# A change to a kernel

A Trainium2 kernel in raw Bass. Each change is traced through the code before it is run; then its result is given, and at the end why.

## The inputs

From the reference program:

~~~python
D_MODEL = 1024
BATCH = 1
SEQ = 256
DEPTH = 2
N_HEADS = 16
HEAD_DIM = D_MODEL // N_HEADS
ROPE_THETA = 10000.0
N_MIXERS = 2
DN_ALPHA = (2 * DEPTH) ** 0.25
DN_BETA = (8 * DEPTH) ** -0.25
LN_EPS = 1e-5
NEG = -1e30
FORCE = 1e9
NSA_KV_GROUPS = 4
NSA_HPG = N_HEADS // NSA_KV_GROUPS
NSA_KV_DIM = NSA_KV_GROUPS * HEAD_DIM
NSA_CMP_LEN = 32
NSA_CMP_STRIDE = 16
NSA_CMP_HIDDEN = 256
NSA_SEL_BLOCK = 64
NSA_SEL_TOPN = 16
NSA_WINDOW = 512
NSA_QB = 64
NSA_IN_DIM = D_MODEL + 6 * NSA_KV_DIM + 3 * N_HEADS
MOBA_BLOCK = 256
MOBA_TOPK = 3
MOBA_QB = 16
MOBA_IN_DIM = 3 * D_MODEL
N_EXPERTS = 16
N_GROUPS = 4
EXPERTS_PER_GROUP = N_EXPERTS // N_GROUPS
TOP_K = 2
D_EXPERT = 512
N_NSA_LAYERS = (DEPTH + 1) // 2
N_MOBA_LAYERS = DEPTH // 2
kernel_name = 'nsa_moba_interleaved_grouped_moe_deepnorm'
~~~

The reference program's inputs, by name, type and shape:

~~~text
x: float32 [1, 256, 1024]
nsa_w_in: float32 [1, 1024, 2608]
nsa_w_out: float32 [1, 1024, 1024]
nsa_cmp_k_w1: float32 [1, 2048, 256]
nsa_cmp_k_w2: float32 [1, 256, 64]
nsa_cmp_v_w1: float32 [1, 2048, 256]
nsa_cmp_v_w2: float32 [1, 256, 64]
nsa_cmp_k_pos: float32 [1, 32, 64]
nsa_cmp_v_pos: float32 [1, 32, 64]
moba_w_in: float32 [1, 1024, 3072]
moba_w_out: float32 [1, 1024, 1024]
router_w: float32 [1024, 16]
router_bias: float32 [16]
moe_w_gate: float32 [2, 16, 1024, 512]
moe_w_up: float32 [2, 16, 1024, 512]
moe_w_down: float32 [2, 16, 512, 1024]
ln_g: float32 [2, 2, 1024]
ln_b: float32 [2, 2, 1024]
~~~

## The kernel

This version passes the check below. Parts that the changes do not touch are left out, as marked.

~~~python
from collections import namedtuple
from contextlib import ExitStack
import numpy as np
import concourse.bass as bass
from concourse import mybir
F32 = mybir.dt.float32
F32R = mybir.dt.float32r
BF16 = mybir.dt.bfloat16
I32 = mybir.dt.int32
ALU = mybir.AluOpType
ACT = mybir.ActivationFunctionType
AX = mybir.AxisListType
P = 128
D, S = 1024, 256
T = S // P
KJ = D // P
H, DH = 16, 64
G, HPG = 4, 4
UNIT = 512
# ... lines 20 to 25 left out
E, EG = 16, 4
# ... lines 27 to 31 left out
WBUF = 3
# ... lines 33 to 77 left out
def build(nc, x, consts, w_in0, w_out0, cmp_kw1, cmp_kw2, cmp_vw1, cmp_vw2, cmp_kpos, cmp_vpos,
          w_in1, w_out1, router_w, router_b, w_gate, w_up, w_down, ln_g, ln_b, ln_cols, out):
    ctx = ExitStack()
    with ctx:
        def sb(name, shape, dt=F32):
            return ctx.enter_context(nc.sbuf_tensor(name, shape, dt))
        def sb_twice(name, shape):
            with nc.sbuf_tensor(name + "_r", shape, F32R) as rounded:
                pass
            return sb(name, shape), rounded
        def sem(name):
            return ctx.enter_context(nc.semaphore(name))
        slot_r = []
        for n in range(SLOT):
            with ExitStack() as room:
                if n:
                    room.enter_context(nc.sbuf_tensor(f"below_slot{n}", [P, n, KJ * UNIT], F32))
                slot_r.append(room.enter_context(nc.sbuf_tensor(f"slot{n}_r", [P, KJ * UNIT], F32R)))
        ring = sb("ring", [P, SLOT, KJ * UNIT])
        wh = sb("wh", [P, WBUF, UNIT], F32R)
        wl = sb("wl", [P, WBUF, UNIT], F32R)
        cst = sb("cst", [P, NCONST])
        X = sb("X", [P, T, D])
        xh = sb("xh", [P, KJ, S], F32R)
        xl = sb("xl", [P, KJ, S], F32R)
        R2, R2r = sb_twice("R2", [P, T * D])
        R3, R3r = sb_twice("R3", [P, T * D])
        R4, R4r = sb_twice("R4", [P, T * D])
        R56, R56r = sb_twice("R56", [P, 6 * D])
# ... lines 107 to 110 left out
        identb = sb("identb", [P, P], BF16)
        causalb = sb("causalb", [P, P], BF16)
        cmaskb = sb("cmaskb", [P, T, CS], BF16)
        over = sb("over", [1, 2], I32)
        ps = ctx.enter_context(nc.psum_tensor("ps", [P, 8, 512], F32))
# ... lines 116 to 120 left out
        def tiny(n):
            used[0] += n
            assert used[0] <= 832
# ... lines 124 to 134 stand in the diff
        stage = [R6[:, n * UNIT:(n + 1) * UNIT] for n in range(2)]
        rope_b = [R6[:, (2 + n) * UNIT:(3 + n) * UNIT] for n in range(2)]
        P0 = R5[:, 2048:2560]
# ... lines 138 to 140 left out
        lnw = R5[:, 0:2 * D].rearrange("p (w c) -> p w c", w=2)
        stat_kv = [R5[:, n * 1024:(n + 1) * 1024].rearrange("p (m g n) -> p m g n", m=CL // 2, g=G) for n in range(2)]
        raw = R2[:, :].rearrange("p (a g u c) -> p a g u c", a=T, g=2 * G, u=2)
# ... lines 144 to 160 left out
        Y_BANK, LOGITS = [4, 5, 6, 5], [4, 7]
# ... lines 162 to 171 left out
        mv = tiny(T * 2).rearrange("p (a s) -> p a s", a=T)
        ve = tiny(T)
        half = tiny(T)
        rstd = tiny(T)
# ... lines 176 to 194 left out
        x_in = [sem(f"x_in{a}") for a in range(T)]
        ident_in, c_in, s_in = sem("ident_in"), sem("c_in"), sem("s_in")
        landed = [[sem(f"landed{s}_{h}") for h in range(2)] for s in range(SLOT + 1)]
# ... lines 198 to 204 stand in the diff
        LS = namedtuple("LS", "xt xh xt_sb proj rope_mul roped copied tr tr_copied s_done mx exp coef scaled "
                              "pt pt_sb pv ot_sb mix ln_in")
        L = LS(*(sem(n) for n in LS._fields))
        base = [LS(*[0] * len(LS._fields)),
                LS(xt=4, xh=4, xt_sb=4, proj=11, rope_mul=8, roped=8, copied=7, tr=8, tr_copied=8, s_done=16, mx=16, exp=16,
                   coef=16, scaled=16, pt=16, pt_sb=16, pv=16, ot_sb=8, mix=4, ln_in=32)]
        gates_t, gates_t_sb = sem("gates_t"), sem("gates_t_sb")
        kcvc_t, stat_done, gelu, hg_t, hgt_sb, w2_done, kc_rope, kc_add, kct, kct_sb, v_blocks = (
            sem(n) for n in "kcvc_t stat_done gelu hg_t hgt_sb w2_done kc_rope kc_add kct kct_sb v_blocks".split())
        c_scored, c_less, c_exp, c_scaled, c_t, c_t_sb = (sem(f"cmp_{n}") for n in "scored less exp scaled t t_sb".split())
        LN = namedtuple("LN", "stats rstd x_ready")
        N = LN(*(sem(f"ln_{n}") for n in LN._fields))
        def ready(k, t, w):
            return 2 * (k * T + t) + w + 1
        RT = namedtuple("RT", "scaled stats y_sb grw xt xt_sb logits fixed score sel pos hot table over xp xl ln_in")
        R = RT(*(sem(f"route_{n}") for n in RT._fields))
        rbase = [RT(*[0] * len(RT._fields)), RT(scaled=1, stats=4, y_sb=4, grw=1, xt=4, xt_sb=4, logits=T, fixed=T, score=T, sel=T, pos=T, hot=1, table=1, over=1,
# ... lines 222 to 228 stand in the diff
        ROPED = [8, 8]
        LAST = [11, 12]
        U0 = [0, 7]
        OUT = [5, 6, 13, 14]
        STREAM = ([("unit", 0), ("unit", 1), ("unit", 2), ("cmp", 0), ("cmp", 1), ("unit", 3), ("unit", 4), ("unit", 5),
                   ("unit", 6)] + [("moe", n) for n in range(6 * PAIRS)] + [("unit", u) for u in range(7, 15)]
                  + [("moe", 6 * PAIRS + n) for n in range(6 * PAIRS)])
        AT = {what: c for c, what in enumerate(STREAM)}
# ... lines 237 to 251 left out
        SLOT_OF, BEFORE = places_of_stream()
        in_halves = lambda what: what[0] != "moe" or what[1] % (6 * PAIRS) >= LASTROUND or what[1] % (6 * PAIRS) in EARLY
        def in_slot(what):
            n = SLOT_OF[AT[what]]
            return ring[:, n] if n < SLOT else extra
        def landing(what, h):
            c = AT[what]
            n = sum(1 for b in range(c + 1) if SLOT_OF[b] == SLOT_OF[c] and (h == 0 or in_halves(STREAM[b])))
            return landed[SLOT_OF[c]][h], 16 * n
# ... lines 261 to 298 left out
            return (P1[m // 2 % 2] if t else P0).rearrange("p (a b k) -> p a b k", a=2, b=2)
        def heads_of(l, m):
            u = m // T
# ... lines 302 to 307 stand in the diff
            def unit_src(u):
                if u < 5:
                    return w_in0[:, NSA_COLS[u]:NSA_COLS[u] + UNIT]
                if u < 7:
                    return w_out0[:, (u - 5) * UNIT:(u - 4) * UNIT]
                if u < 13:
                    return w_in1[:, (u - 7) * UNIT:(u - 6) * UNIT]
                return w_out1[:, (u - 13) * UNIT:(u - 12) * UNIT]
            def slot_free(what):
                if BEFORE[AT[what]]:
                    wait_consumed(sp, BEFORE[AT[what]])
                elif SLOT_OF[AT[what]] == SLOT:
                    l = what[1] // (6 * PAIRS)
                    sp.wait_ge(L.mix, base[l].mix + 2 * T)
            def load_unit(u, h0=0, h1=2):
                what = ("unit", u)
                slot_free(what)
                for h in range(h0, h1):
                    sp.dma_start(in_slot(what).rearrange("p (j n) -> p j n", j=KJ)[:, 4 * h:4 * h + 4],
                                 unit_src(u).rearrange("(j p) n -> p j n", p=P)[:, 4 * h:4 * h + 4]
                                 ).then_inc(landing(what, h)[0], 16)
# ... lines 329 to 359 left out
            def load_ln(k, signal):
                l, s = k // 2, k % 2
                sp.dma_start(lnw[:, 0], ln_g[l, s:s + 1].to_broadcast([P, D])).then_inc(signal, 16)
                sp.dma_start(lnw[:, 1], ln_b[l, s:s + 1].to_broadcast([P, D])).then_inc(signal, 16)
            def spare_rounds(rd, l):
                with sp.Fori(0, ROUNDS - 1) as rho:
                    with sp.Fori(0, PAIRS) as i:
                        experts = [sp.snap(2 * i), sp.snap(2 * i + 1)]
                        sp.wait_ge(rd.gathered, sp.snap(2 * i + 2 * PAIRS * rho + 1))
                        for k in range(3):
                            for e in range(2):
                                sp.dma_start(ring[:, 2 * k + e], expert_src(l, experts[e], k)).then_inc(rd.w, 16)
                    sp.wait_ge(rd.comb, 2 * T * PAIRS * (rho + 1))
# ... lines 373 to 381 stand in the diff
                sp.dma_start(posT[:, s], pos_).then_inc(s_in, 16)
            sp.dma_start(wgt[:, :, :], w_in0[:, 2560:2608].rearrange("(j p) n -> p j n", p=P)).then_inc(s_in, 16)
            sp.dma_start(rw[:, :, :], router_w.rearrange("(j p) n -> p j n", p=P)).then_inc(s_in, 16)
            sp.dma_start(lncol, ln_cols.rearrange("p (l w j) -> p l w j", l=2, w=2)).then_inc(s_in, 16)
            sp.dma_start(rb, router_b.to_broadcast([P, E])).then_inc(s_in, 16)
            load_unit(1)
            load_unit(2)
# ... lines 389 to 392 left out
            for l in range(2):
                B, C = base[l], rbase[l]
                ahead = SLOT - 2
                if l:
                    for u in range(7, 15):
                        load_unit(u)
                for n in range(ahead):
                    load_expert(6 * PAIRS * l + n)
                sp.wait_ge(L.pt, B.pt + ITEMS[l])
# ... lines 402 to 414 stand in the diff
                    sp.wait_ge(main.comb, 2 * T * PAIRS * (l + 1))
                    spare_rounds(spare[l], l)
            for a in range(T):
                sp.wait_ge(N.x_ready, ready(3, a, 1))
                sp.dma_start(out[a * P:(a + 1) * P, :], X[:, a]).then_inc(out_done, 16)
            sp.wait_ge(out_done, 16 * T)
        def bc(ap, axis, n):
            ap = ap.unsqueeze(axis)
            shape = list(ap.shape)
            shape[axis] = n
            return ap.to_broadcast(shape)
        V = [R4[:, 0:D].rearrange("p (a c) -> p a c", a=T), R4[:, :].rearrange("p (a c) -> p a c", a=T)]
        kT = R3[:, :].rearrange("p (j t) -> p j t", t=S)
        @block.tensor
        def _(pe):
            mm, tp = nc.tensor.matmul, nc.tensor.transpose
            def transpose_tile(a, signal, bank, wait):
                for w in range(2):
                    wait(w)
                    for jj in range(4):
# ... lines 435 to 440 stand in the diff
                if n >= 4:
                    if ropes(l, n - 3):
# ... lines 443 to 445 left out
                for j in range(KJ):
                    c = chunk(U0[l] + i, j)
                    pe.wait_ge(w_lo, c + 1)
                    for a in range(T):
                        to, tok = ps[:, (n + a) % 4, :], slice(a * P, (a + 1) * P)
# ... lines 451 to 457 left out
            def project_first(l):
                B = base[l]
                for a in range(T):
                    for j in range(KJ):
# ... lines 462 to 465 left out
                        to, tok = ps[:, a, :], slice(a * P, (a + 1) * P)
                        mm(to, xh[:, j, tok], FIRST_HI[l][j], start=(j == 0), stop=False)
                        mm(to, xh[:, j, tok], first_lo_at(l, j), start=False, stop=False)
# ... lines 469 to 475 stand in the diff
                               (lambda w: pe.wait_ge(N.x_ready, ready(1, a, w))))
            def transpose_roped(l, r):
                B = base[l]
# ... lines 479 to 481 left out
                elif l == 0:
# ... lines 483 to 488 left out
            def scores(l, m):
                B = base[l]
# ... lines 491 to 498 left out
                to = [ps[:, 2 * t + a, 0:2 * n].rearrange("p (b k) -> p b k", b=2) for a in range(2)]
# ... lines 500 to 512 left out
            def transpose_probs(l, m):
                B = base[l]
# ... lines 515 to 524 left out
            def times_v(l, m):
                B = base[l]
# ... lines 527 to 538 left out
                if l == 0 and t:
                    pe.wait_ge(c_t_sb, 1)
                    rows = slice(32 * (u % 4), 32 * (u % 4) + 32)
                    last = mm(out_of(0, u, 0), vblk[rows, u // 4, :], PTc[rows, u // 4, :], start=False, stop=True,
                              skip_group_check=True)
                last.then_inc(L.pv, 1)
            def compressed_scores():
                pe.wait_ge(kct_sb, 1)
                pe.wait_ge(v_blocks, 1)
                for a in range(2):
                    mm(ps[:, 6 + a, 0:T * P], identb[:, :], bc(cmaskb[:, :, :], 2, H // 2), start=True, stop=False,
                       skip_group_check=True)
# ... lines 551 to 565 left out
            def attention(l):
                n = ITEMS[l]
                for m in range(n + 3):
# ... lines 569 to 580 left out
                    if l == 0 and m == 3:
                        compressed_probs_transposed()
                    if m >= 3:
# ... lines 584 to 597 stand in the diff
                mm(ps[:, bank, :], const("alphai"), X[:, a, w * UNIT:(w + 1) * UNIT],
                   start=True, stop=stop, skip_group_check=True)
            def transpose_y(l, a, w):
                n = 2 * a + w
                pe.wait_ge(R.y_sb, rbase[l].y_sb + n + 1)
                for jj in range(4):
                    last = tp(ps[:, Y_BANK[n], jj * P:(jj + 1) * P], Y[:, a, (4 * w + jj) * P:(4 * w + jj + 1) * P], ident)
                last.then_inc(R.xt, 1)
            def logits(l, a, w):
                pe.wait_ge(R.xt_sb, rbase[l].xt_sb + (2 if a == 0 else 3 + w))
                if a == 0 and w == 0:
                    pe.wait_ge(R.grw, rbase[l].grw + 1)
# ... lines 610 to 616 left out
            def count_before(a):
                before, ones = const("before"), const("ones")
                to = ps[:, LOGITS[a], 3 * E:4 * E]
# ... lines 620 to 624 left out
                for b in range(T):
                    last = mm(ps[0:1, 7, 4 * E:5 * E], ones[:, 0:1], sel[:, b], start=False, stop=(b == T - 1),
                              skip_group_check=True)
# ... lines 628 to 690 left out
            def experts(l):
# ... lines 692 to 745 left out
            def spare_round(rd, rho):
                with pe.Fori(0, PAIRS) as i:
# ... lines 748 to 758 left out
                    pe.wait_ge(rd.h, n1)
                    transpose_hidden(rd)
                    pe.wait_ge(rd.gsum, n1)
# ... lines 762 to 771 stand in the diff
                    pe.wait_ge(L.copied, B.copied + 2)
                    for w in range(2):
                        for g in range(G):
                            for a in range(T):
                                blk = raw[:, a, G * w + g].rearrange("p u c -> p (u c)")
                                last = tp(ps[:, 4 + 2 * w + g // 2, (g % 2) * S + a * P:(g % 2) * S + (a + 1) * P], blk, ident)
# ... lines 778 to 866 left out
                most = pe.value_load(over[0:1, 0:1], min_val=0, max_val=S)
# ... lines 868 to 871 left out
        def _(act):
            copy = nc.scalar.copy
# ... lines 874 to 879 left out
            def tr_copy(l, r):
                B = base[l]
# ... lines 882 to 890 left out
                copy(dst, ps[:, 4 + r % 2, 0:n * P].rearrange("p (b t) -> p b t", b=n)).then_inc(L.tr_copied, 1)
            def copy_rows(rd, xe, bank, js, n):
                copy(xe[:, js.start:js.stop, 0:n], ps[:, bank, :].rearrange("p (j c) -> p j c", c=n)).then_inc(rd.xa, 1)
# ... lines 894 to 897 left out
            def experts(l):
                rd, g0 = main, DUOS * l
                for part in (1, 3):
                    act.wait_ge(rd.gathered, 4 * g0 + part + 1)
# ... lines 902 to 907 stand in the diff
                    act.wait_ge(rd.y0, n + 1)
                    scale_y(rd, 0)
                    act.wait_ge(rd.y, n + 1)
                    scale_y(rd, 1)
                    if i // 2 + 1 < DUOS:
# ... lines 913 to 918 stand in the diff
                    act.wait_ge(rd.gathered, 2 * n1)
                    copy_rows(rd, XeT[0], 3, range(4, 8), 2 * SLOTS)
                    act.wait_ge(rd.gate_done, n1)
# ... lines 922 to 924 left out
                    scale_y(rd, 0)
                    act.wait_ge(rd.y, n1)
# ... lines 927 to 946 stand in the diff
                x_hi(1)
                if l == 0:
                    for i in range(1, 5):
                        for j in range(KJ):
                            split_hi(i, j)
                            if i == 1 and j in (1, 3):
                                n = j // 2
                                act.wait_ge(L.proj, B.proj + n + 1)
                                copy(raw[:, n], bc(ps[:, n, :].rearrange("p (g c) -> p g c", g=2 * G), 2, 2)).then_inc(L.copied, 1)
# ... lines 956 to 999 left out
                for m in range(n):
# ... lines 1001 to 1006 left out
                    for a in range(2):
                        for b in range(2):
                            last = nc.scalar.activation(probs(m)[:, a, b], ps[:, 2 * (m % T) + a, b * k:(b + 1) * k], ACT.Exp,
# ... lines 1010 to 1015 stand in the diff
                def rows_copy(a, w):
                    if (a, w) == (1, 1):
                        act.wait_ge(L.mix, B.mix + 4)
                    else:
                        act.wait_ge(R.stats, C.stats + 2 * a + w + 1)
                    copy(Y[:, a, w * UNIT:(w + 1) * UNIT], ps[:, 2 * a + w, :]).then_inc(R.y_sb, 1)
                def rows_transposed(a, w):
                    n = 2 * a + w
                    act.wait_ge(R.xt, C.xt + n + 1)
                    copy(yT[:, 4 * w:4 * w + 4, a * P:(a + 1) * P], ps[:, Y_BANK[n], :].rearrange("p (j t) -> p j t", j=4)
                         ).then_inc(R.xt_sb, 1)
# ... lines 1027 to 1032 stand in the diff
                    nc.scalar.activation(sc[:, a], bs[:, a], ACT.Sigmoid, scale=-1.0).then_inc(R.score, 1)
                rows_copy(0, 0)
# ... lines 1035 to 1053 stand in the diff
                        spare_round(spare[l], rho)
                        act.wait_ge(spare[l].comb, 2 * T * PAIRS * (rho + 1))
                        act.sem_inc(round_over, 1)
        @block.gpsimd
        def _(pool):
            tt = nc.gpsimd.tensor_tensor
            steps = [0]
            def step(ins):
                steps[0] += 1
                ins.then_inc(pool_step, 1)
                pool.wait_ge(pool_step, steps[0])
# ... lines 1065 to 1072 left out
            def experts(l):
                rd = main
                for g in range(DUOS):
                    n = DUOS * l + g
                    pool.wait_ge(rd.onehot, n + 1)
                    if g:
                        pool.wait_ge(rd.gt, 2 * n)
                    weigh(rd, slice(4 * g, 4 * g + 4), 4)
                    if g == 0:
                        rows_lo(l, 1)
# ... lines 1083 to 1090 left out
            for l in range(2):
                B, C = base[l], rbase[l]
                for r in range(8):
                    pool.wait_ge(L.rope_mul, B.rope_mul + r + 1)
                    n = 256 if l == 0 and r < 4 else UNIT
                    tt(stage[r % 2][:, 0:n], stage[r % 2][:, 0:n], rope_b[r % 2][:, 0:n], ALU.add).then_inc(L.roped, 1)
                    if l == 0 and r == 7:
                        pool.wait_ge(kc_rope, 1)
                        n = 64
                        tt(kcr[0:n, :].rearrange("p (u c) -> p u c", u=2), bc(kca[0:n, :], 1, 2), bc(kcb[0:n, :], 1, 2),
                           ALU.add).then_inc(kc_add, 1)
# ... lines 1102 to 1107 stand in the diff
                        to = in_slot(("unit", U0[1]))[:, j * UNIT:(j + 1) * UNIT]
                        tt(first_lo_at(1, j), to, FIRST_HI[1][j], ALU.subtract).then_inc(first_lo, 1)
                for k in (2 * l, 2 * l + 1):
                    for t in range(T):
                        if k == 1:
                            first_unit_lo((range(0, 2), range(2, 5))[t])
                        pool.wait_ge(N.stats, k * T + t + 1)
                        tt(rstd[:, t:t + 1], ve[:, t:t + 1], half[:, t:t + 1], ALU.pow).then_inc(N.rstd, 1)
                        if k == 2 * l and t == 0:
                            rows_lo(l, 0)
                    if k == 2 * l:
                        pool.wait_ge(R.table, C.table + 1)
                        experts(l)
                        pool.wait_ge(R.over, C.over + 1)
                        most = pool.value_load(over[0:1, 0:1], min_val=0, max_val=S)
# ... lines 1123 to 1131 left out
        def _(dve):
            tt, ts, copy = nc.vector.tensor_tensor, nc.vector.tensor_scalar, nc.vector.tensor_copy
            stt = nc.vector.scalar_tensor_tensor
            steps = [0]
            def step(ins):
                steps[0] += 1
                ins.then_inc(dve_step, 1)
                dve.wait_ge(dve_step, steps[0])
            def mask_copies():
                dve.wait_ge(c_in, 16)
# ... lines 1142 to 1149 stand in the diff
                    tt(xl[:, j, t], ps[:, n, :].rearrange("p (j t) -> p j t", j=4), xh[:, j, t], ALU.subtract).then_inc(L.xt_sb, 1)
            def split_lo(u, j):
                c = chunk(u, j)
                dve.wait_ge(w_hi, c + 1)
                tt(wl[:, c % WBUF], in_slot(("unit", u))[:, j * UNIT:(j + 1) * UNIT], wh[:, c % WBUF], ALU.subtract).then_inc(w_lo, 1)
# ... lines 1155 to 1166 left out
            def rope(l, r):
                B = base[l]
# ... lines 1169 to 1177 left out
                src, to, to_b = ps[:, n % 4, 0:nh * DH], stage[r % 2][:, 0:nh * DH], rope_b[r % 2][:, 0:nh * DH]
                if l == 0 and nh == 8:
                    src = src.rearrange("p (a i c) -> p a i c", a=2, i=4)
                    to, to_b = (v.rearrange("p (i a c) -> p a i c", a=2, i=4) for v in (to, to_b))
                else:
                    src, to, to_b = (v.rearrange("p (h c) -> p h c", h=nh) for v in (src, to, to_b))
# ... lines 1184 to 1192 left out
            def attention_max(l, m):
                B = base[l]
# ... lines 1195 to 1218 left out
            def coefficients(l, m):
                B = base[l]
                dve.wait_ge(L.exp, B.exp + m + 1)
                if m >= 3:
                    dve.wait_ge(L.scaled, B.scaled + m - 2)
                c = coef[:, m % 3]
                last = nc.vector.reciprocal(c, sums[:, m % 3])
                if l == 0:
                    step(last)
                    jq, t = divmod(m, T)
                    g = gates[:, t, H:3 * H].rearrange("p (b u a i) -> p u i a b", b=2, u=2, a=2)
                    last = tt(c, c, g[:, jq // 4, jq % 4], ALU.mult)
                last.then_inc(L.coef, 1)
            def half_stats(t, w, bank, signal, n):
                dve.wait_ge(signal, n)
                return nc.vector.bn_stats(bst[:, t, w, :], ps[:, bank + w, :])
# ... lines 1235 to 1246 stand in the diff
                for w in range(2):
# ... lines 1248 to 1261 stand in the diff
                step(tt(c1, bc(v, 2, EG), bc(v, 3, EG), ALU.subtract))
                step(tt(c1, c1, low, ALU.is_gt))
                step(nc.vector.tensor_reduce(out_, c1, AX.X, ALU.add))
            def choose(C, a):
                dve.wait_ge(R.score, C.score + a + 1)
                step(tt(bs[:, a], sc[:, a], rb, ALU.add))
# ... lines 1268 to 1289 left out
            def fix_logits(l, a):
                C = rbase[l]
# ... lines 1292 to 1312 left out
            def slot_tables(rd, b):
                gt = ps[:, 3, 0:T * P]
                ts(PmT[:, b], gt.rearrange("p (a c) -> p a c", a=T), 0.0, None, ALU.is_gt)
                nc.vector.tensor_reduce(slot_gate, gt, AX.X, ALU.add).then_inc(rd.gsum, 1)
            def rest_y(rd, w):
                stt(Yp[1][w], ps[:, 2 + w, :], slot_gate, Yp[0][w], ALU.mult, ALU.subtract).then_inc(rd.y_lo, 1)
            def experts(l):
                rd, g0 = main, DUOS * l
                for part in (0, 2):
                    dve.wait_ge(rd.gathered, 4 * g0 + part + 1)
                    copy_rows(rd, XeT[0], part, range(2 * part, 2 * part + 2), 4 * SLOTS)
                for i in range(PAIRS):
                    n, g = PAIRS * l + i, DUOS * l + i // 2
                    more = i // 2 + 1 < DUOS
                    if more and i % 2 == 0:
# ... lines 1328 to 1333 stand in the diff
                    dve.wait_ge(rd.up_done, n + 1)
                    hidden(rd)
                    dve.wait_ge(rd.ht, n + 1)
                    copy_hidden(rd)
                    if more:
                        part = 2 * (i % 2)
                        dve.wait_ge(rd.gathered, 4 * g + 4 + part + 1)
                        copy_rows(rd, XeT[(i // 2 + 1) % 2], 1, range(2 * part, 2 * part + 2), 4 * SLOTS)
# ... lines 1342 to 1347 stand in the diff
                    n1 = dve.snap(i + PAIRS * rho + 1)
                    dve.wait_ge(rd.shift, rho + 1)
                    one_hot(rd, bass.ds(2 * i, 2), 2)
# ... lines 1351 to 1357 left out
                    dve.wait_ge(rd.gt, n1)
                    slot_tables(rd, 0)
# ... lines 1360 to 1373 stand in the diff
                            if i == 1 and j == 0:
                                mask_copies()
# ... lines 1376 to 1384 left out
                    tt(gate_w[:, :, :, 1, 0:3 * H], wgt.rearrange("p (b j) c -> p b j c", b=2), gate_w[:, :, :, 0, 0:3 * H], ALU.subtract).then_inc(w_lo, 1)
# ... lines 1386 to 1407 left out
                for m in range(n + 4):
# ... lines 1409 to 1414 left out
                    if 2 <= m < n + 2:
                        dve.wait_ge(L.pt, B.pt + m - 1)
                        copy(PTb[m % T].rearrange("p a b k c -> p a (b k c)"), ps[:, 4:6, 0:2 * P * (m % T + 1)]).then_inc(L.pt_sb, 1)
                    if l == 0 and m == 2:
# ... lines 1419 to 1429 stand in the diff
                half_stats(0, 1, 0, L.mix, B.mix + 2).then_inc(R.stats, 1)
                dve.wait_ge(R.stats, C.stats + 2)
                layer_norm(2 * l, 0, 0, L.ln_in, B.ln_in + 32, copied=C.y_sb)
                half_stats(1, 0, 2, L.mix, B.mix + 3).then_inc(R.stats, 1)
                fix_logits(l, 0)
                choose(C, 0)
                places(C, 0)
                one_hot_tile(0).then_inc(R.hot, 1)
                step(gate_values(C, 0))
                half_stats(1, 1, 2, R.y_sb, C.y_sb + 4).then_inc(R.stats, 1)
                dve.wait_ge(R.stats, C.stats + 4)
# ... lines 1441 to 1448 stand in the diff
                    ln_shift(1, w).then_inc(N.x_ready, 1)
                places(C, 1)
# ... lines 1451 to 1458 stand in the diff
                        spare_round(spare[l], rho)
                        dve.wait_ge(spare[l].comb, 2 * T * PAIRS * (rho + 1))
# ... lines 1461 to 1469 stand in the diff
                    split_x(1, 1)
def kernel(**inputs):
# ... lines 1472 to 1475 left out
    beside = lambda w: w.reshape(2, 2, 4, DH, D).transpose(0, 2, 1, 3, 4).reshape(D, D)
# ... lines 1477 to 1489 left out
    for name, v in arrays.items():
        v = np.ascontiguousarray(v)
        feed[f"in_{name}"] = v
        args.append(nc.dram_tensor(f"in_{name}", v.shape, mybir.dt.from_np(v.dtype), kind="ExternalInput").ap())
    args.append(nc.dram_tensor("out", (S, D), F32, kind="ExternalOutput").ap())
# ... lines 1495 to 1497 left out
~~~

## The check

Each version is built for the chip and then run in the instruction-level simulator with its race detector on. The run must end, and the outputs must be finite and agree with the reference within bounds. A version can fail by a data race, a semaphore race, a deadlock, NaN or inf, wrong values, a read of memory that it has not written, or a refusal by the build. The simulator fills memory that was never written with NaN and refuses most reads of bytes that still belong to an earlier tile. The race detector takes semaphore waits and drains, with what follows from them, as order. Queue order serves between TensorE's matmuls and transposes, except in the row-tile case below; on another engine it does not order a compute instruction's write after an earlier compute instruction's read, whatever the distance. It also counts as data races, when nothing orders them, two engines on one PSUM bank and 32-partition quadrant, reads included; two matmuls from different row tiles of one tiling mode into one bank and quadrant; and two Pool instructions in which different Q7 cores both read or both write the same 16 partitions, the cores being counted from each operand's start partition. A wait on an engine's compute instruction covers its earlier compute instructions. Most reads of SBUF or PSUM bytes last written under another tensor's name are refused, padding included.

## Change 1, to the kernel above

~~~diff
--- before.py
+++ after.py
@@ -124,11 +124,22 @@
             return small[:, used[0] - n:used[0]]
         qT = R2[:, :].rearrange("p (j t) -> p j t", j=KJ)
         OT = [R6[:, 1536 + j * S:1536 + (j + 1) * S] for j in range(6)] + [R5[:, 2560 + j * S:2560 + (j + 1) * S] for j in range(2)]
+        R5r, R6r = R56r[:, 0:3 * D], R56r[:, 3 * D:6 * D]
+        OT_HI = [R6r[:, 1536 + j * S:1536 + (j + 1) * S] for j in range(6)] + [R5r[:, 2560:2560 + S]]
+        OT_LO = [R2r[:, j * S:(j + 1) * S] for j in range(7)]
+        OT2_HI = [R6r[:, 1536 + u * 512:2048 + u * 512] for u in range(3)]
+        OT2_LO = [R2r[:, u * 512:(u + 1) * 512] for u in range(3)]
+        flat = [v[:, :, :].rearrange("p j t -> p (j t)").rearrange("p (n c) -> p n c", c=UNIT) for v in (xh, xl)]
+        WO_HI = [[flat[0][:, 0], flat[0][:, 1], flat[1][:, 0], flat[1][:, 1], wh[:, 0], flat[0][:, 2], flat[0][:, 3]],
+                 [flat[1][:, 2], flat[1][:, 3], wh[:, 1], wh[:, 2], wl[:, 0], wl[:, 1], wl[:, 2]]]
+        PIECED = [7, 5]
+        WO_AT = [[0] * 2 + [1] * 14, [0] + [1, 2] * 3 + [1]]
+        WO = [[(w, j) for w in range(2) for j in range(n)] for n in PIECED]
         OT2 = [R6[:, 1536 + u * 512:2048 + u * 512] for u in range(3)] + [R5[:, 2560:3072]]
         parts = lambda v: [v[:, n * UNIT:(n + 1) * UNIT] for n in range(v.shape[1] // UNIT)]
         FIRST_HI = [parts(R3r[:, :]) + parts(R4r[:, 0:D]) + parts(R56r[:, 5 * D:6 * D]),
                     parts(R2r[:, :]) + parts(R56r[:, 2 * D:3 * D]) + parts(R56r[:, 5 * D:6 * D])]
-        Y = R2[:, :].rearrange("p (a c) -> p a c", a=T)
+        Y = R4[:, :].rearrange("p (a c) -> p a c", a=T)
         yT = R3[:, :].rearrange("p (j t) -> p j t", j=KJ)
         Xp = [v[:, :, :].rearrange("p j t -> p (j t)").rearrange("p (a j c) -> p a j c", a=T, j=KJ) for v in (xh, xl)]
         XeT = [v[:, :].rearrange("p (j c) -> p j c", j=KJ) for v in (R2, R3)]
@@ -198,7 +209,8 @@
         first_hi, first_lo = sem("first_hi"), sem("first_lo")
         w_hi, w_lo, w_used = sem("w_hi"), sem("w_lo"), sem("w_used")
         cmpw_used = sem("cmpw_used")
-        bconst = sem("bconst")
+        wo_hi, wo_lo = sem("wo_hi"), sem("wo_lo")
+        bconst, blank = sem("bconst"), sem("blank")
         out_done = sem("out_done")
         padded, round_over = sem("padded"), sem("round_over")
         dve_step, pool_step = sem("dve_step"), sem("pool_step")
@@ -222,7 +234,7 @@
                                                xp=2 * T, xl=2 * T, ln_in=32)]
         RD = namedtuple("RD", "gate_half gate_done up_done gathered onehot gp silu h xe xa gt gsum ht ht_sb y0 y y_hi y_lo comb")
         main = RD(*(sem(f"{n}_main") for n in RD._fields))
-        XD = namedtuple("XD", "w " + " ".join(RD._fields) + " shift")
+        XD = namedtuple("XD", "w " + " ".join(f for f in RD._fields if f != "gate_half") + " shift")
         spare = [XD(*(sem(f"{n}_more{l}") for n in XD._fields)) for l in range(2)]
         NSA_COLS = [1024, 1536, 2048, 0, 512]
         ROPE0 = [2, 0]
@@ -302,6 +314,11 @@
             return [u, u] if l == 0 else [2 * u, 2 * u + 1]
         def out_of(l, u, b):
             return ps[:, 6 + u % 2, 0:S] if l == 0 else ps[:, 6 + u % 2, b * S:(b + 1) * S]
+        def wo_lo_at(l, w, j):
+            return slot_r[SLOT_OF[AT[("unit", OUT[2 * l + w])]]][:, j * UNIT:(j + 1) * UNIT]
+        def wo_chunks(l, m):
+            first, many = sum(WO_AT[l][:m]), WO_AT[l][m]
+            return [(first + n, WO[l][first + n]) for n in range(many)]
         block = ctx.enter_context(nc.Block())
         @block.sync
         def _(sp):
@@ -373,9 +390,8 @@
                     sp.sem_inc(round_over, 1)
             sp.dma_start(cst[:, 0:P], consts[:, 0:P]).then_inc(ident_in, 16)
             sp.dma_start(X[:, 0], x[0:P]).then_inc(x_in[0], 16)
-            load_unit(0, 0, 1)
+            load_unit(0)
             sp.dma_start(X[:, 1], x[P:2 * P]).then_inc(x_in[1], 16)
-            load_unit(0, 1, 2)
             sp.dma_start(cst[:, P:], consts[:, P:]).then_inc(c_in, 16)
             for s, (w2_, pos_) in enumerate(((cmp_kw2, cmp_kpos), (cmp_vw2, cmp_vpos))):
                 sp.dma_start(w2[:, s], w2_.rearrange("(k p) n -> p k n", p=P)).then_inc(s_in, 16)
@@ -402,13 +418,13 @@
                 load_ln(2 * l, L.ln_in)
                 for n in range(ahead, SLOT + 1):
                     load_expert(6 * PAIRS * l + n)
-                sp.wait_ge(N.x_ready, ready(2 * l, T - 1, 1))
-                load_ln(2 * l + 1, R.ln_in)
                 load_halves(6 * PAIRS * l + SLOT + 1)
                 for n in range(SLOT + 3, LASTROUND):
                     load_expert(6 * PAIRS * l + n)
                 for n in range(LASTROUND, 6 * PAIRS, 2):
                     load_halves(6 * PAIRS * l + n)
+                sp.wait_ge(N.x_ready, ready(2 * l, T - 1, 1))
+                load_ln(2 * l + 1, R.ln_in)
                 sp.wait_ge(R.over, C.over + 1)
                 most = sp.value_load(over[0:1, 0:1], min_val=0, max_val=S)
                 with sp.If(most > SLOTS):
@@ -435,6 +451,9 @@
                         j = 4 * w + jj
                         last = tp(ps[:, bank + w, jj * P:(jj + 1) * P], X[:, a, j * P:(j + 1) * P], ident)
                     last.then_inc(signal, 1)
+            def keep_warm(bank, n):
+                for _ in range(n):
+                    mm(ps[:, bank, :], identb[:, :], bc(causalb[:, :], 1, 4), start=True, stop=True, skip_group_check=True)
             def project(l, i):
                 B = base[l]
                 n = 2 * i
@@ -469,7 +488,7 @@
                         last = mm(to, xl[:, j, tok], FIRST_HI[l][j], start=False, stop=(j == KJ - 1))
                         if j == KJ - 1:
                             last.then_inc(L.proj, 1)
-                        if a == 0 and j == 3:
+                        if a == 0 and j == (6, 4)[l]:
                             transpose_x(l, 1)
             def transpose_x(l, a):
                 transpose_tile(a, L.xt, 2 * a, (lambda w: pe.wait_ge(x_in[a], 16)) if l == 0 else
@@ -584,14 +603,21 @@
                         times_v(l, m - 3)
             def mix_out(l, a, w, js):
                 B, u = base[l], OUT[2 * l + w]
+                if a == 0 and w == 0 and js.start == 0:
+                    pe.wait_ge(wo_lo, (14, 24)[l])
                 for j in js:
                     if a == 0 and w == 0:
                         pe.wait_ge(L.ot_sb, B.ot_sb + j + 1)
-                    if a == 0 and j % 4 == 0:
-                        pe.wait_ge(*landing(("unit", u), j // 4))
-                    last = mm(ps[:, 2 * a + w, :], OT[j][:, a * P:(a + 1) * P],
-                              in_slot(("unit", u))[:, j * UNIT:(j + 1) * UNIT],
-                              start=False, stop=(j == KJ - 1), skip_group_check=True)
+                    if a == 0 and j == PIECED[l]:
+                        pe.wait_ge(*landing(("unit", u), 1))
+                    to, tok = ps[:, 2 * a + w, :], slice(a * P, (a + 1) * P)
+                    if j >= PIECED[l]:
+                        last = mm(to, OT[j][:, tok], in_slot(("unit", u))[:, j * UNIT:(j + 1) * UNIT],
+                                  start=False, stop=(j == KJ - 1), skip_group_check=True)
+                    else:
+                        mm(to, OT_HI[j][:, tok], WO_HI[w][j], start=False, stop=False, skip_group_check=True)
+                        mm(to, OT_HI[j][:, tok], wo_lo_at(l, w, j), start=False, stop=False, skip_group_check=True)
+                        last = mm(to, OT_LO[j][:, tok], WO_HI[w][j], start=False, stop=False, skip_group_check=True)
                 if j == KJ - 1:
                     last.then_inc(L.mix, 1)
             def seed(bank, a, w, stop):
@@ -762,10 +788,14 @@
                     pe.wait_ge(rd.ht_sb, n1)
                     from_hidden(rd, [ring[:, 4], ring[:, 5]], [(k, w) for w in range(2) for k in range(FJ)])
                     combine(rd, 0, (pe.snap(2 * i + 2 * PAIRS * rho + 1), pe.snap(2 * i + 2 * PAIRS * rho + 2)))
-            pe.wait_ge(ident_in, 16)
+            pe.wait_ge(blank, 2)
             for l in range(2):
                 B, C = base[l], rbase[l]
+                keep_warm(4 if l == 0 else 1, (9, 14)[l])
+                if l == 0:
+                    pe.wait_ge(ident_in, 16)
                 transpose_x(l, 0)
+                keep_warm(4, (7, 5)[l])
                 project_first(l)
                 project(l, 1)
                 if l == 0:
@@ -902,6 +932,9 @@
                     copy_rows(rd, XeT[0], part, range(2 * part, 2 * part + 2), 4 * SLOTS)
                 for i in range(PAIRS):
                     n, g = PAIRS * l + i, DUOS * l + i // 2
+                    if i == 1:
+                        act.wait_ge(R.over, rbase[l].over + 1)
+                        most = act.value_load(over[0:1, 0:1], min_val=0, max_val=S)
                     act.wait_ge(rd.gate_done, n + 1)
                     silu(rd)
                     act.wait_ge(rd.gsum, n + 1)
@@ -913,6 +946,7 @@
                         part = 2 * (i % 2) + 1
                         act.wait_ge(rd.gathered, 4 * g + 4 + part + 1)
                         copy_rows(rd, XeT[(i // 2 + 1) % 2], 1, range(2 * part, 2 * part + 2), 4 * SLOTS)
+                return most
             def spare_round(rd, rho):
                 with act.Fori(0, PAIRS) as i:
                     n1 = act.snap(i + PAIRS * rho + 1)
@@ -927,20 +961,22 @@
                     scale_y(rd, 1)
             for l in range(2):
                 B, C = base[l], rbase[l]
-                def x_hi(a):
-                    for w in range(2):
+                def x_hi(a, ws=range(2)):
+                    for w in ws:
                         n = 2 * a + w
                         act.wait_ge(L.xt, B.xt + n + 1)
                         copy(xh[:, 4 * w:4 * w + 4, a * P:(a + 1) * P], ps[:, n, :].rearrange("p (j t) -> p j t", j=4)
                              ).then_inc(L.xh, 1)
-                def first_unit_hi():
-                    for j in range(KJ):
+                def first_unit_hi(js=range(KJ)):
+                    for j in js:
                         if j % 4 == 0:
                             act.wait_ge(*landing(("unit", U0[l]), j // 4))
                         copy(FIRST_HI[l][j], in_slot(("unit", U0[l]))[:, j * UNIT:(j + 1) * UNIT]).then_inc(first_hi, 1)
                 if l == 0:
-                    x_hi(0)
-                    first_unit_hi()
+                    x_hi(0, (0,))
+                    first_unit_hi(range(0, 1))
+                    x_hi(0, (1,))
+                    first_unit_hi(range(1, KJ))
                 else:
                     first_unit_hi()
                     x_hi(0)
@@ -1010,6 +1046,9 @@
                                                         bias=nmax[:, m % 2, a, b:b + 1],
                                                         accum_out=sums[:, m % 3, a, b:b + 1])
                     last.then_inc(L.exp, 1)
+                    for n_, (w, j) in wo_chunks(l, m):
+                        act.wait_ge(*landing(("unit", OUT[2 * l + w]), j // 4))
+                        copy(WO_HI[w][j], in_slot(("unit", OUT[2 * l + w]))[:, j * UNIT:(j + 1) * UNIT]).then_inc(wo_hi, 1)
                     if l == 0 and m == 1:
                         act.wait_ge(c_less, 1)
                         nc.scalar.activation(Pc, Pc, ACT.Exp).then_inc(c_exp, 1)
@@ -1027,6 +1066,8 @@
                 def rows_hi(a, w):
                     c = slice(64 * w, 64 * w + 64)
                     act.wait_ge(N.x_ready, ready(2 * l, a, w))
+                    if a == 0 and w == 0:
+                        act.wait_ge(L.mix, B.mix + 3)
                     copy(Xp[0][:, a, :, c], X[:, a].rearrange("p (c j) -> p j c", j=KJ)[:, :, c]).then_inc(R.xp, 1)
                 def score(a):
                     act.wait_ge(R.fixed, C.fixed + a + 1)
@@ -1035,19 +1076,17 @@
                 rows_copy(0, 1)
                 rows_transposed(0, 0)
                 rows_transposed(0, 1)
+                rows_copy(1, 0)
+                score(0)
                 rows_hi(0, 0)
                 rows_hi(0, 1)
-                rows_copy(1, 0)
-                score(0)
                 rows_transposed(1, 0)
                 rows_copy(1, 1)
                 rows_transposed(1, 1)
                 score(1)
                 rows_hi(1, 0)
                 rows_hi(1, 1)
-                experts(l)
-                act.wait_ge(R.over, C.over + 1)
-                most = act.value_load(over[0:1, 0:1], min_val=0, max_val=S)
+                most = experts(l)
                 with act.If(most > SLOTS):
                     act.wait_ge(main.comb, 2 * T * PAIRS * (l + 1))
                     with act.Fori(0, ROUNDS - 1) as rho:
@@ -1102,6 +1141,11 @@
                 for m in range(ITEMS[l]):
                     pool.wait_ge(L.coef, B.coef + m + 1)
                     tt(probs(m), probs(m), bc(coef[:, m % 3], 3, (m % T + 1) * P), ALU.mult).then_inc(L.scaled, 1)
+                    for n, (w, j) in wo_chunks(l, m):
+                        if n == wo_chunks(l, m)[0][0]:
+                            pool.wait_ge(wo_hi, len(WO[0]) * l + n + 1)
+                            tt(wo_lo_at(l, w, j), in_slot(("unit", OUT[2 * l + w]))[:, j * UNIT:(j + 1) * UNIT], WO_HI[w][j],
+                               ALU.subtract).then_inc(wo_lo, 1)
                 def first_unit_lo(js):
                     for j in js:
                         pool.wait_ge(first_hi, KJ + j + 1)
@@ -1142,8 +1186,8 @@
                 copy(identb[:, :], ident).then_inc(bconst, 1)
                 copy(causalb[:, :], const("causal")).then_inc(bconst, 1)
                 copy(cmaskb[:, :, :], const("cmask").rearrange("p (t k) -> p t k", t=T)).then_inc(bconst, 1)
-            def split_x(l, a):
-                for w in range(2):
+            def split_x(l, a, ws=range(2)):
+                for w in ws:
                     n = 2 * a + w
                     dve.wait_ge(L.xh, base[l].xh + n + 1)
                     j, t = slice(4 * w, 4 * w + 4), slice(a * P, (a + 1) * P)
@@ -1235,12 +1279,12 @@
             def ln_stats(k, t):
                 step(nc.vector.bn_aggr(mv[:, t], bst[:, t].rearrange("p w s -> p (w s)")))
                 ts(ve[:, t:t + 1], mv[:, t, 1:2], EPS, None, ALU.add).then_inc(N.stats, 1)
-            def ln_scale(t, w, bank):
+            def ln_scale(t, w, bank, to=None):
                 c = slice(w * UNIT, (w + 1) * UNIT)
-                return stt(X[:, t, c], ps[:, bank + w, :], mv[:, t, 0:1], lnw[:, 0, c], ALU.subtract, ALU.mult)
-            def ln_shift(t, w):
+                return stt(X[:, t, c] if to is None else to, ps[:, bank + w, :], mv[:, t, 0:1], lnw[:, 0, c], ALU.subtract, ALU.mult)
+            def ln_shift(t, w, source=None):
                 c = slice(w * UNIT, (w + 1) * UNIT)
-                return stt(X[:, t, c], X[:, t, c], rstd[:, t:t + 1], lnw[:, 1, c], ALU.mult, ALU.add)
+                return stt(X[:, t, c], X[:, t, c] if source is None else source, rstd[:, t:t + 1], lnw[:, 1, c], ALU.mult, ALU.add)
             def layer_norm(k, t, bank, ln_in, ln_n, between=None, copied=None):
                 ln_stats(k, t)
                 dve.wait_ge(ln_in, ln_n)
@@ -1248,14 +1292,14 @@
                     if copied is not None:
                         dve.wait_ge(R.y_sb, copied + w + 1)
                     steps[0] += 1
-                    ln_scale(t, w, bank).then_inc(dve_step, 1)
+                    ln_scale(t, w, bank, ps[:, bank + w, :] if k % 2 else None).then_inc(dve_step, 1)
                 first = steps[0] - 1
                 if between:
                     between()
                 dve.wait_ge(N.rstd, k * T + t + 1)
                 for w in range(2):
                     dve.wait_ge(dve_step, first + w)
-                    ln_shift(t, w).then_inc(N.x_ready, 1)
+                    ln_shift(t, w, ps[:, bank + w, :] if k % 2 else None).then_inc(N.x_ready, 1)
             def ranks(v, n, out_):
                 c1 = cg[:, 0:n * EG * EG].rearrange("p (g i j) -> p g i j", i=EG, j=EG)
                 low = bc(const("lower").rearrange("p (i j) -> p i j", i=EG), 1, n)
@@ -1328,6 +1372,9 @@
                         dve.wait_ge(rd.gathered, 4 * g + 4)
                         dve.wait_ge(rd.gp, g + 1)
                         one_hot(rd, slice(2 * i + 4, 2 * i + 8), 4)
+                    if i == 1:
+                        dve.wait_ge(R.over, rbase[l].over + 1)
+                        most = dve.value_load(over[0:1, 0:1], min_val=0, max_val=S)
                     dve.wait_ge(rd.gt, n + 1)
                     slot_tables(rd, i % 2)
                     dve.wait_ge(rd.silu, n + 1)
@@ -1342,6 +1389,7 @@
                     for w in range(2):
                         dve.wait_ge(rd.y_hi, 2 * n + w + 1)
                         rest_y(rd, w)
+                return most
             def spare_round(rd, rho):
                 ts(pos, pos, float(-SLOTS), None, ALU.add).then_inc(rd.shift, 1)
                 with dve.Fori(0, PAIRS) as i:
@@ -1360,14 +1408,18 @@
                     for w in range(2):
                         dve.wait_ge(rd.y_hi, dve.snap(2 * i + 2 * PAIRS * rho + w + 1))
                         rest_y(rd, w)
+            nc.vector.memset(identb[:, :], 0.0).then_inc(blank, 1)
+            nc.vector.memset(causalb[:, :], 0.0).then_inc(blank, 1)
             for l in range(2):
                 B, C = base[l], rbase[l]
                 if l == 0:
-                    split_x(0, 0)
+                    split_x(0, 0, (0,))
                     for j in range(KJ):
                         dve.wait_ge(first_hi, j + 1)
                         to = in_slot(("unit", U0[0]))[:, j * UNIT:(j + 1) * UNIT]
                         tt(first_lo_at(0, j), to, FIRST_HI[0][j], ALU.subtract).then_inc(first_lo, 1)
+                        if j == 0:
+                            split_x(0, 0, (1,))
                     split_x(0, 1)
                     for i in range(1, 5):
                         for j in range(KJ):
@@ -1419,11 +1471,25 @@
                         compressed_scale()
                     if l == 0 and m == 3:
                         compressed_copy()
+                    for c, (w, j) in wo_chunks(l, m - 1)[1:] if 1 <= m < n else []:
+                        dve.wait_ge(wo_hi, len(WO[0]) * l + c + 1)
+                        tt(wo_lo_at(l, w, j), in_slot(("unit", OUT[2 * l + w]))[:, j * UNIT:(j + 1) * UNIT], WO_HI[w][j],
+                           ALU.subtract).then_inc(wo_lo, 1)
                     if m >= 4 and m % T:
                         dve.wait_ge(L.pv, B.pv + m - 3)
                         u = (m - 4) // T
-                        if l == 0:
+                        if l == 0 and u < 7:
+                            step(copy(OT_HI[u], ps[:, 6 + u % 2, 0:S]))
+                            tt(OT_LO[u], ps[:, 6 + u % 2, 0:S], OT_HI[u], ALU.subtract).then_inc(L.ot_sb, 1)
+                        elif l == 0:
                             copy(OT[u], ps[:, 6 + u % 2, 0:S]).then_inc(L.ot_sb, 1)
+                        elif u < 2:
+                            step(copy(OT2_HI[u], ps[:, 6 + u % 2, :]))
+                            tt(OT2_LO[u], ps[:, 6 + u % 2, :], OT2_HI[u], ALU.subtract).then_inc(L.ot_sb, 2)
+                        elif u == 2:
+                            step(copy(OT_HI[4], ps[:, 6 + u % 2, 0:S]))
+                            tt(OT_LO[4], ps[:, 6 + u % 2, 0:S], OT_HI[4], ALU.subtract).then_inc(L.ot_sb, 1)
+                            copy(OT[5], ps[:, 6 + u % 2, S:2 * S]).then_inc(L.ot_sb, 1)
                         else:
                             copy(OT2[u], ps[:, 6 + u % 2, :]).then_inc(L.ot_sb, 2)
                 half_stats(0, 0, 0, L.mix, B.mix + 1).then_inc(R.stats, 1)
@@ -1441,8 +1507,8 @@
                 ln_stats(2 * l, 1)
                 dve.wait_ge(L.ln_in, B.ln_in + 32)
                 ln_scale(1, 0, 2)
+                ln_scale(1, 1, 2).then_inc(R.scaled, 1)
                 fix_logits(l, 1)
-                ln_scale(1, 1, 2).then_inc(R.scaled, 1)
                 choose(C, 1)
                 dve.wait_ge(R.scaled, C.scaled + 1)
                 for w in range(2):
@@ -1451,8 +1517,7 @@
                 one_hot_tile(1).then_inc(main.onehot, 1)
                 gate_values(C, 1).then_inc(R.table, 1)
                 nc.vector.tensor_reduce(over[0:1, 0:1], ps[0:1, 7, 4 * E:5 * E], AX.X, ALU.max).then_inc(R.over, 1)
-                experts(l)
-                most = dve.value_load(over[0:1, 0:1], min_val=0, max_val=S)
+                most = experts(l)
                 with dve.If(most > SLOTS):
                     dve.wait_ge(main.comb, 2 * T * PAIRS * (l + 1))
                     with dve.Fori(0, ROUNDS - 1) as rho:
@@ -1461,9 +1526,9 @@
                         dve.sem_inc(round_over, 1)
                 n = 2 * T * (PAIRS * (l + 1) - 1)
                 half_stats(0, 0, 4, main.comb, n + 1)
-                half_stats(1, 0, 6, main.comb, n + 2)
                 step(half_stats(0, 1, 4, main.comb, n + 3))
                 layer_norm(2 * l + 1, 0, 4, R.ln_in, C.ln_in + 32)
+                half_stats(1, 0, 6, main.comb, n + 2)
                 step(half_stats(1, 1, 6, main.comb, n + 4))
                 layer_norm(2 * l + 1, 1, 6, R.ln_in, C.ln_in + 32, (lambda: split_x(1, 0)) if l == 0 else None)
                 if l == 0:
~~~

### Trace

1. Hunks in order.
 - Aliases: `OT_HI`, `OT_LO`, `WO_HI` over R6r, R5r, R2r, xh, xl, wh, wl; `Y` moves from R2 to R4.
 - Semaphores `wo_hi`, `wo_lo`, `blank` added; `gate_half` dropped from the spare sets.
 - `wo_lo_at` and `wo_chunks` added.
 - SP: unit 0 loaded whole; second `load_ln` placed after the expert loads.
 - PE: `keep_warm`; second transpose later; split-product `mix_out`.
 - ACT: `most` loaded in `experts`; `x_hi` and `first_unit_hi` interleaved; WO_HI copies; `rows_hi` waits for mix; rows reordered.
 - Pool and DVE: WO low parts, split OT copies, `blank` memsets, odd layer norms through PSUM, reordered statistics, early `ln_scale(1, 1, 2)`.

2. Warm-up. Are identb and causalb written before PE reads them? Two memsets increment `blank`, and PE waits for 2. The operands are bf16 [128,128] and [128,4,128], giving 512 fp32 columns: one bank. DVE later overwrites both in `mask_copies`, inside i=1. Before that, `split_x(0, 1)` waits for L.xh 3 and 4, ACT waited for L.xt 3 and 4, and those transposes follow both warm-up groups on PE. The Trainium skill on TensorE states that matmuls complete in program order, so the overwrite follows the reads.

3. Layer 1 warm-up in bank 1, 14 matmuls. Printed bank 1 readers in `experts` are `copy_rows` for duos before the last. The last pair passes through the hidden and output stages after them; the exact PE waits are in lines left out. The bank 4 group follows transposes waiting for x_ready 5 and 6. Those increments come from `ln_shift(0, w)`, the last DVE reads of banks 4 and 5. Closed for bank 4; no printed conflict for bank 1.

4. First projection. PE at a=0 needs low parts up to j=6 in layer 0 before issuing the transpose of token 1. ACT order is xh 1, hi 0, xh 2, hi 1..7, then `x_hi(1)`. DVE gives lo 0, `split_x` w=1, lo 1..7, then `split_x(0, 1)`. Nothing before j=6 needs token 1. In layer 1 PE needs lo 0..4 before that transpose; Pool makes 0..1 and 2..4 before token 1's N.stats wait. No cycle.

5. WO chunk counts. Layer 0: `[0]*2+[1]*14` gives 14 over 16 items, and 2*7 entries. Layer 1: 0,1,2,1,2,1,2,1 gives 10 over 8 items, and 2*5 entries. Pool waits wo_hi 1 at m=2 and 14 at m=15; layer 1 starts at 15. DVE takes second chunks for m-1 = 2, 4, 6 at m = 3, 5, 7, all below 8. Thus wo_lo reaches 14, then 14+7+3=24, the two PE waits. Can mixed Pool and DVE increments satisfy 24 early? No: 24 is the total. Layer 1 increments follow layer 0's wait through attention.

6. Slot cycle: ACT makes a chunk after exp(m), without needing coefficient m. Pool waits for it after scaling m. DVE at m+1 waits for ACT's item m, whose maximum precedes it. DVE's coefficient m waits for exp(m) and, from m=3, for item m-3 scaled. No cycle appears.

7. Who still reads the new WO_HI homes? xh, xl, wh and wl serve projection. The first copy follows Exp 2 in layer 0 or Exp 1 in layer 1, hence scores issued after projection on PE. Chunk reads wait for `landing(..., j // 4)`, covering j=0..3 and 4..6. The low part is written in place over the same slot bytes under slot_r, and PE reads slot_r. Full-precision chunks j=7, or 5..7, stay under `ring`, with PE waiting for half 1. A later landing increment on the slot follows consumption; mix follows wo_lo, which follows ACT's wait.

8. OT_LO against qT. At m=5 DVE writes R2 columns 0..255 after pv 2, so scores of unit 0 are done, and times_v had waited for `c_t_sb`, placing compressed scores behind it. Mid trip m=9 writes u=2, columns 512..767. Layer 1 writes 512 columns for two chunks per u, matching `[2 * u, 2 * u + 1]`. u=2 writes OT_HI[4], OT_LO[4] and OT[5]; u=3 writes OT[6..7]. Increments sum to 8. Each high copy is waited for by `step` before its subtraction, as the Trainium skill's VectorE warning about same-engine read-after-write demands.

9. Releasing WO_HI. rows_hi for a=0 overwrites xh 0..1023, which holds WO_HI[0][0..1]. It waits for mix+3, and the printed statistics order maps that to a=1, w=0: the last w=0 reader. For a=1, xh 1024..2047 also holds only w=0 chunks. Pool's rows_lo(l, 0) writes xl 0..1023, WO_HI[0][2..3], also finished at mix 3, if it follows R.xp in its left-out lines. xl 1024.. holds w=1 chunks, but rows_lo(l, 1) comes after R.table, after mix 4. The suspicion that w=1 weights are overwritten early closes on this layout.

10. Y in R4. V was there; rows_copy(0, 0) waits for statistics after mix 1, behind all times_v. OT_LO in R2 remains readable for token 1. Other R4 users in the routing phase lie in omitted alias lines and cannot be checked.

11. ACT reorder. rows_copy(1, 0) needs stats 3, which DVE produces before `fix_logits(l, 0)`. score(0) then serves choose(0). rows_hi(0, *) needs x_ready 1 and 2, already ahead in DVE order. rows_copy(1, 1) provides y_sb 4 without waiting on anything behind that DVE wait. No deadlock.

12. Odd layer norm. ln_scale writes fp32 into the PSUM bank that bn_stats read. `step(half_stats(0, 1, ...))` and `step(half_stats(1, 1, ...))` wait for a later DVE instruction and cover the earlier read too. ln_shift waits on `first + w`, so its PSUM input is complete. Each has one PSUM tensor input. comb order n+1, n+3 for token 0 then n+2, n+4 works.

13. load_ln moved: lnw is overwritten only after x_ready of token 1, and R.ln_in is needed only after the experts, whose loads do not depend on it. `value_load` at i=1 follows R.over 1 or 2 on both engines. Net semaphore growth is one. A spare use of `rd.gate_half` would fail in omitted lines; none is printed.

14. Forecast: the riskiest new access is the overwrite of xh and xl after WO_HI use, closed by `act.wait_ge(L.mix, B.mix + 3)` plus the chunk layout. Remaining risk is omitted aliases of R4, wh and wl. No printed line leads to a failure, so a pass is expected.

Verdict before the run: it passes the check (chance of passing: 72 in 100).

### Result

The version passed the check. It also gave the right result on a Trainium2 chip.

## Why change 1 passed

A near version failed with a data race:

~~~text
RaceCondition: Single-core race (core 0)
WRITE(R2) without proper synchronization with prior op READ(R2_r) which is PE instruction #702, but this WRITE is only synchronized with PE instructions through #699.
Prior Instruction I-1341 :  PE Matmult out=[dt.float32@ps_set+512:[[4096, 128], [1, 512]]] in=[dt.float32r@xl_set+1024:[[2048, 128], [1, 512]], dt.float32r@R2_r_set:[[2048, 128], [1, 128]]] start_tensor_calc=False stop_tensor_calc=False tile_size=(128, 128) tile_position=(0, 0) 
Current Instruction I-4299 : ACT TensorCopy wait:S[route_stats]>=1 out=[dt.float32@R2_set:[[2048, 128], [1, 512]]] in=[dt.float32@ps_set:[[4096, 128], [1, 512]]]  update:S[route_y_sb]++1
~~~

From that version to this one:

~~~diff
--- before.py
+++ after.py
@@ -140,5 +140,5 @@
         FIRST_HI = [parts(R3r[:, :]) + parts(R4r[:, 0:D]) + parts(R56r[:, 5 * D:6 * D]),
                     parts(R2r[:, :]) + parts(R56r[:, 2 * D:3 * D]) + parts(R56r[:, 5 * D:6 * D])]
-        Y = R2[:, :].rearrange("p (a c) -> p a c", a=T)
+        Y = R4[:, :].rearrange("p (a c) -> p a c", a=T)
         yT = R3[:, :].rearrange("p (j t) -> p j t", j=KJ)
         Xp = [v[:, :, :].rearrange("p j t -> p (j t)").rearrange("p (a j c) -> p a j c", a=T, j=KJ) for v in (xh, xl)]
~~~

The change makes `mix_out` read R2 throughout the output projection: `OT_LO = [R2r[:, j * S:(j + 1) * S] for j in range(7)]`. The place that could most easily break is the routing copy. ACT's `rows_copy(0, 0)` waits only for the first route_stats increment. That follows `half_stats(0, 0, 0, L.mix, B.mix + 1)`, so it orders only the group for token tile 0, w=0. The groups for w=1 and token tile 1 still have to read OT_LO.

In the near version Y was in R2. PE #702 reads columns 0 to 127 of `R2_r` with `xl_set+1024`, which is `WO_HI[1][0]`, into bank 1. It is the third product of j=0 in the w=1 group. The ACT write covers columns 0 to 511 of R2 and is ordered only through #699, three matmuls earlier.

The line that keeps this right is `Y = R4[:, :].rearrange("p (a c) -> p a c", a=T)`. R4 holds V, read by `times_v`. PE issues all of those reads before the product with j=7 that ends the first group, because that product waits for the eighth `L.ot_sb` increment, which DVE gives after the last `L.pv`. A wait on mix 1 covers those reads, because the check takes a wait on an engine's compute instruction to cover its earlier compute instructions. The deciding rule, from the check and the message, is that a write needs a wait covering every earlier read of the same bytes by another engine. Before this change `mix_out` read no R2, so Y could live there.

The trace in hindsight. The forecast was right. Step 10 decided it: `rows_copy(0, 0)` comes "behind all times_v", and "OT_LO in R2 remains readable for token 1". The near message confirms the hazard already inside token tile 0, in its w=1 group. Step 8 rightly placed OT_LO in R2. Step 14 ranked another overwrite as the riskiest; that is a ranking, and the near run points to Y. Steps 3, 9, 10, 13 and 14 left points to omitted lines: bank 1 users, the order in `rows_lo`, other R4 aliases, spare uses of `gate_half`, and aliases of wh and wl. The pass settles these for the checker on the paths it ran; the spare path is not known to have run. The chip run shows only that its result was right.

To carry over. When an operand of a chain of matmul groups moves into a reused buffer, list every later writer of those bytes and check that its wait covers the last group that reads them, not only the first.
